# A change to a kernel

A Trainium2 kernel in raw Bass for eight cores. Each change is traced through the code before it is run; then its result is given, and at the end why.

## The inputs

From the reference program:

~~~python
D_MODEL = 1024
BATCH = 8
SEQ = 2048
DEPTH = 1
DEC_BATCH = 128
DEC_SEQ = 8
PAST_LEN = 16384
PAGE_SIZE = 128
D_A = D_MODEL
D_B = D_MODEL
K_A = 3
K_B = 31
PLE_DIM = 256
EPS = 1e-6
LN_EPS = 1e-5
SPLITS = [D_A, 2 * D_A, 3 * D_A, 4 * D_A,
          4 * D_A + D_B, 4 * D_A + 2 * D_B, 4 * D_A + 3 * D_B,
          4 * D_A + 3 * D_B + D_MODEL]
D_IN = 4 * D_A + 3 * D_B + 2 * D_MODEL
kernel_name = "hybrid_shortconv_conformer_conv_decoder_step"
def setup_inputs(seed: int = 0) -> dict:
    key = jax.random.key(seed)
    ks = jax.random.split(key, 24)
    f32 = jnp.float32
    def nrm(k, shape, scale):
        return jax.random.normal(k, shape, f32) * scale
    return {
        "x_prompt": nrm(ks[0], (BATCH, SEQ, D_MODEL), 1.0),
        "x_sample": nrm(ks[1], (DEC_BATCH, DEC_SEQ, D_MODEL), 1.0),
        "state_conv_a": nrm(ks[2], (DEPTH, DEC_BATCH, K_A - 1, D_A), 1.0),
        "state_conv_b": nrm(ks[3], (DEPTH, DEC_BATCH, K_B - 1, D_B), 0.5),
        "p_prompt": nrm(ks[4], (DEPTH, BATCH, SEQ, PLE_DIM), 1.0),
        "p_sample": nrm(ks[5], (DEPTH, DEC_BATCH, DEC_SEQ, PLE_DIM), 1.0),
        "g_mix": 1.0 + nrm(ks[6], (DEPTH, D_MODEL), 0.02),
        "w_in": nrm(ks[7], (DEPTH, D_MODEL, D_IN), D_MODEL ** -0.5),
        "w_conv_a": nrm(ks[8], (DEPTH, K_A, D_A), K_A ** -0.5),
        "w_out_a": nrm(ks[9], (DEPTH, D_A, D_MODEL), D_A ** -0.5),
        "w_conv_b": nrm(ks[10], (DEPTH, K_B, D_B), K_B ** -0.5),
        "b_conv_b": nrm(ks[11], (DEPTH, D_B), 0.02),
        "ln_g": 1.0 + nrm(ks[12], (DEPTH, D_B), 0.02),
        "ln_b": nrm(ks[13], (DEPTH, D_B), 0.02),
        "w_out_b": nrm(ks[14], (DEPTH, D_B, D_MODEL), D_B ** -0.5),
        "w_o": nrm(ks[15], (DEPTH, D_MODEL, D_MODEL), D_MODEL ** -0.5),
        "w_pe": nrm(ks[16], (DEPTH, PLE_DIM, D_MODEL), PLE_DIM ** -0.5),
        "g_ple": 1.0 + nrm(ks[17], (DEPTH, D_MODEL), 0.02),
        "w_pg": nrm(ks[18], (DEPTH, D_MODEL, D_MODEL), D_MODEL ** -0.5),
        "g_final": 1.0 + nrm(ks[19], (D_MODEL,), 0.02),
    }
~~~

## The kernel

This version passes the check below. Parts that the changes do not touch are left out, as marked.

~~~python
import contextlib
import numpy as np
import concourse.bass as bass
import concourse.mybir as mybir
from concourse.bass_utils import run_bass_kernel_spmd
F32 = mybir.dt.float32
BF16 = mybir.dt.bfloat16
AF = mybir.ActivationFunctionType
ALU = mybir.AluOpType
D = 1024
NCH = 8
EPS = 1e-6
LN_EPS = 1e-5
NTOK = 2176
NTB = 1152
V_GMIX, V_GPLE, V_BCONV, V_LNG, V_LNB = 0, 8, 16, 24, 32
V_WCA = 40
NV = 64
BLOCKS = [
    dict(row0=0, t0=0, wb=288, pb=256),
    dict(row0=1152, t0=512, wb=512, pb=512),
]
NP = 512
# ... lines 24 to 35 stand in the diff
NTA = 5
BORDER = [7, 0, 1, 2, 3, 4, 5, 6]
# ... lines 38 to 51 left out
        self.bi, self.row0, self.wb, self.pb = bi, blk["row0"], blk["wb"], blk["pb"]
        self.sw = self.wb - self.pb
        self.U = NP // self.pb
        self.uw = 2 * self.wb
        self.n = self.U * self.wb
        self.N = 2 * self.n
        self.last = bi == len(BLOCKS) - 1
        self.nt = self.N // 128
# ... lines 60 to 62 left out
    def pcols(self, a):
        return a[:, :, 0:self.pb]
    def scols(self, a):
        return a[:, :, self.pb:self.wb]
# ... lines 67 to 82 left out
class Queue:
    def __init__(self, e, sems, tally, done):
        self.e, self.sems, self.tally, self.done, self.seen = e, sems, tally, done, {}
    def wait_ge(self, *steps):
        for step in steps:
            if step is not None:
                sem, n = self.tally.value(step)
                if self.seen.get(sem, 0) < n:
                    self.seen[sem] = n
                    self.e.wait_ge(self.sems[sem], n)
    def inc(self, *steps):
        self.tally.mark(self.done, 1, steps)
        return self.sems[self.done], 1
    def landed(self, sem, *steps):
        self.tally.mark(sem, 16, steps)
        return self.sems[sem], 16
# ... lines 99 to 111 left out
class Steps:
    def __init__(self, q, tally):
# ... lines 114 to 123 stand in the diff
    out_proj = out_res = out_turn = emb = emb_act = emb_act_half = emb_add = final_scale = last_add = last_scale = state_out = nothing
def walk(v):
    left, weights = v.left, v.tally.weights
    blocks = [Block(i) for i in range(len(BLOCKS))]
    count = dict(unit=0, stat=0, pair=0, tmp=0, wdif=0)
    pairs = [0, 1, 2, 3]
    def new(what):
# ... lines 131 to 137 left out
    def emptied(un, *steps):
        left["ps", un[1]] = left["ps", un[1] + 1] = steps
    ring = dict(nl=0, nd=0, done=set())
# ... lines 141 to 146 left out
    def wuse(nm, j, c0=0):
        t = len(v.used)
        v.used.append((nm, c0, j))
        if weights:
            if t >= ring["nl"]:
                pump(NRING)
            assert t < ring["nl"] and weights[t] == (nm, c0, j)
        return t
    def wfree(t, *steps):
        left["ring", t % NRING] = steps
        ring["done"].add(t)
        while ring["nd"] in ring["done"]:
            ring["nd"] += 1
        pump()
# ... lines 161 to 187 left out
    def stat(src, after, half=False, sink=None):
# ... lines 189 to 201 left out
    def do_block(B):
        bi, U, nt, last = B.bi, B.U, B.nt, B.last
        nxt = [] if last else blocks[bi + 1].tiles
        count["tmp"] = count["wdif"] = 0
        ntmp = TW // B.uw
        def talloc():
            return new("tmp") % ntmp
        def tleft(t, *steps):
            left["tmp", t] = steps
        def product8(un, t, u, sis=(0, 1), src="u"):
            for si in sis:
                v.product(B, un, t, src, u, si)
        def proj(t, u, src="u"):
# ... lines 215 to 217 left out
        def halves(t, src, u, un):
            for si in range(2):
                for q in range(2):
# ... lines 221 to 227 stand in the diff
        def mm(un):
            return "mm", un[0], 1
# ... lines 230 to 241 left out
        def glu(j, u, bv, bg):
            t = talloc()
            v.glu(B, j, u, bv, bg, t)
            done = "glu", B.bi, j, u
            tleft(t, done)
# ... lines 247 to 263 stand in the diff
            if j == 0:
                v.square_sum(B, j, p, None)
# ... lines 266 to 274 left out
        def layer_stats():
# ... lines 276 to 344 left out
        def weight_sums(c0, ja, jb):
            ca, cb = c0 if type(c0) is tuple else (c0, c0)
            ta, tb = wuse("in", ja, ca), wuse("in", jb, cb)
            i = new("wdif") % 2
            d = ("wx" if ca != cb else "wd", i)
            v.weight_sums(B, (c0, ja), ta, tb, d)
            gw[c0, ja] = ta, tb, d
        def seven(key, keep, evac, fill, mid, order=(1, 0)):
# ... lines 353 to 386 left out
        def seven_gates(c0, ja, jb, fill, mid):
            ga, gb = tget(c0 == 8 or ja == 7), tget(c0 == 8 or jb == 7)
            key = c0, ja
# ... lines 390 to 399 left out
        def glu_late(j):
            t = wuse("in", j, 5)
            bg = proj(t, 0)
            wfree(t, mm(bg))
            glu(j, 0, held2[j], bg)
# ... lines 405 to 412 stand in the diff
            bh, bc = proj(th, 0), proj(tc, 0)
            short_s(j, 0, bh, bc)
            wfree(th, mm(bh))
# ... lines 416 to 419 left out
            def fill():
# ... lines 421 to 429 left out
            def mid(end):
# ... lines 431 to 472 left out
        tg, tah, ready = {}, {}, {}
# ... lines 474 to 595 left out
        def emb(ti, split=False):
# ... lines 597 to 618 left out
        if bi == 0:
# ... lines 620 to 687 left out
            turn(7, 5)
            half(0, 1, [0])
# ... lines 690 to 697 stand in the diff
            v.glu_out(B, 0)
# ... lines 699 to 704 left out
            v.glu_out(B, 1)
# ... lines 706 to 711 stand in the diff
            v.half_sums(B, 0)
# ... lines 713 to 723 left out
        for j in range(2, NCH):
# ... lines 725 to 734 stand in the diff
            if j < 5:
                v.half_sums(B, (0, 1, 3)[j - 2])
        flush(pend_taps)
        if bi:
            lru = [0, 2, 1, 3]
        else:
            flush(pend_sums)
            conv(6)
            c = count["pair"]
            lru = [pairs[(c + i) % 4] for i in range(4)]
# ... lines 745 to 755 stand in the diff
            tmp_to_pool(left, B, i)
# ... lines 757 to 764 left out
        use_pairs(*o0)
# ... lines 766 to 771 stand in the diff
        use_pairs(1)
# ... lines 773 to 844 left out
        got = out_proj(1)
# ... lines 846 to 875 left out
    for B in blocks:
        do_block(B)
def tmp_to_pool(left, B, i):
    key = "own", (i // 2 if B.U == 2 else i)
    left[key] = left.get(key, ()) + left.get(("tmp", i), ())
def emit(nc, tally):
    def din(name, shape):
        return nc.dram_tensor(name, shape, F32, kind="ExternalInput").ap()
    def dout(name, shape):
        return nc.dram_tensor(name, shape, F32, kind="ExternalOutput").ap()
# ... lines 886 to 897 stand in the diff
    vecs_d = din("vecs", [128, NV])
    gfin_d = din("gfin", [128, D])
    gmix_d = din("gmix", [128, D])
    y_d = dout("y", [NTOK, D])
# ... lines 902 to 912 stand in the diff
        idb = sb("idb", [128, 128], BF16)
        onesf = sb("onesf", [128, 32], F32)
# ... lines 915 to 920 left out
        uT = sb("uT", [128, NCH, NTB], BF16)
        yaT = sb("yaT", [128, NCH, NTB], BF16)
# ... lines 923 to 931 stand in the diff
        pT = regb[:, 2 * D:2 * D + 2 * NTB].rearrange("p (q t) -> p q t", t=NTB)
# ... lines 933 to 943 stand in the diff
        xs = [xsa[:, D * i:D * i + D] for i in range(NXS)]
# ... lines 945 to 954 left out
        pgo = [t[:, 12 * HMAX:12 * HMAX + D] for t in (xsb, mis)]
# ... lines 956 to 958 left out
        tmp = sb("tmp", [128, TW], F32)
# ... lines 960 to 963 left out
        vkeeps = [sb(f"vkeep{i}", [128, 2, 64], F32)[:] for i in range(3)]
        skeep = sb("skeep", [128, NCH, 34], F32)
        ps = st.enter_context(nc.psum_tensor("ps", [128, 8, 512], F32))
        psb = ps.bitcast(BF16)
        sem = {nm: st.enter_context(nc.semaphore(nm)) for nm in SEMAPHORES}
        def pp(B, un):
            return ps[:, un[1]:un[1] + 2, 0:B.wb]
        def tmp_at(B, t):
            return tmp[:, B.uw * t:B.uw * t + B.uw]
# ... lines 973 to 984 left out
        def vcol(off, j=0):
            return vecs[:, off + j:off + j + 1]
# ... lines 987 to 990 left out
        def shifted(rows, w, step, n):
            return bass.AP(tensor=rows.tensor, offset=rows.offset, ap=[[NG * w, 32], [step, 4], [1, n]])
# ... lines 993 to 1016 left out
        class Tensor(Steps):
# ... lines 1018 to 1021 left out
            def turn(self, i, b):
                q = self.q
                q.wait_ge("idb", ("xo", i), *self.left.get(("ps", b), ()))
                for k in range(NCH):
                    mm = q.e.transpose(out=psb[:, b, k * 128:(k + 1) * 128], in_=xo[i % 4][:, k * 128:(k + 1) * 128],
                                       identity=idb[:])
                mm.then_inc(*q.inc(("turned", i)))
            def product(self, B, un, t, src, u, si, part=None):
                q, b = self.q, un[1] + si
                ks = range(NCH) if part is None else range(4 * part, 4 * part + 4)
                c0 = B.uw * u + B.wb * si
# ... lines 1033 to 1036 left out
                if src == "u":
                    q.wait_ge(*[("uT", B.bi, i) for i in range(c0 // 128, (c0 + B.wb + 127) // 128)])
                for k in ks:
                    if src != "u":
                        q.wait_ge((src, B.bi, k, u if src == "ya" else B.U - 1))
                    mm = q.e.matmul(ps[:, b, 0:B.wb], lhsT=ring[t % NRING][:, 128 * k:128 * k + 128],
                                    rhs=of[:, k, c0:c0 + B.wb], start=(k == 0), stop=(k == NCH - 1))
# ... lines 1044 to 1061 stand in the diff
                                                start=(st == 0), stop=(st == 1),
                                                tile_position=(0, 32 * cg), skip_group_check=True)
                    mm.then_inc(*q.inc(("cvr", bi, j, i), *([("cv", bi, j)] if i == len(parts) - 1 else [])))
            def layer_stats(self, B, un, lt):
                q, w = self.q, B.N // 4
                for i, (src, nm) in enumerate(((accs, "accs"), (accq, "accq"))):
                    q.wait_ge("onesf", (nm, B.bi, 7, 0), (nm, B.bi, 7, 1), *self.left.get(("ps", un[1] + i), ()))
# ... lines 1069 to 1073 left out
            def seven(self, B, at, p, b, wsrc, usrc, s, first):
                q, bi, wb = self.q, B.bi, B.wb
                c0 = wb * s
# ... lines 1077 to 1144 left out
        class Scalar(Steps):
            def begin(self):
# ... lines 1147 to 1150 left out
            def stat(self, k, src, after, half, sink):
                q = self.q
                of = {"x0": x0, "xs": xsh, "A": Abuf, "B": Bbuf}[src[0]][src[1]]
                to = junk if sink is None else xn[sink]
                q.wait_ge(*after, *(self.left.get("junk", ()) if sink is None else ()))
                if sink is not None:
                    q.wait_ge(*self.left.get(("us", 0), ()))
                q.e.activation(out=h2(to), in_=of, func=AF.Square, accum_out=ssq[:, k:k + 1]).then_inc(*q.inc(("sq", k)))
            def scale_x0(self, i, k, act):
# ... lines 1160 to 1164 left out
            def glu(self, B, j, u, bv, bg, t):
                q = self.q
# ... lines 1167 to 1193 stand in the diff
                if j == 0:
                    q.wait_ge(*self.left.get("accq", ()))
# ... lines 1196 to 1198 left out
                to = tmp_at(B, t) if type(t) is int else tile(B, t)
                q.wait_ge(*self.left.get(("tmp", t) if type(t) is int else t[0:2], ()))
                q.e.activation(out=to[:, 0:B.n], in_=cbuf[:, j, r0:r0 + B.n], func=AF.Square) \
                    .then_inc(*q.inc(("cc", B.bi, j, p)))
            def layer_stats(self, B, un, lt):
                q, w, bi = self.q, B.N // 4, B.bi
                t = tile(B, lt)
                tm, tv, ts = t[:, 0:w], t[:, w:2 * w], t[:, 2 * w:4 * w]
# ... lines 1207 to 1306 left out
        class Vector(Steps):
# ... lines 1308 to 1316 left out
            def scale_x0(self, i, k, act):
# ... lines 1318 to 1324 left out
            def turn(self, i, b):
                q = self.q
                q.wait_ge("vecs", ("turned", i))
                q.e.tensor_tensor(out=uT[:, :, 128 * i:128 * i + 128],
                                  in0=psb[:, b, :].rearrange("p (k t) -> p k t", t=128),
                                  in1=vecs[:, V_GMIX:V_GMIX + 8].unsqueeze(2).to_broadcast([128, NCH, 128]),
                                  op=ALU.mult).then_inc(*q.inc(("uT", 0, i)))
            def glu(self, B, j, u, bv, bg, t):
                q, gj, v = self.q, 8 * B.bi + j, j % 2
                tg, pv, keep = B.two(tmp_at(B, t)), pp(B, bv), vkeeps[j % 3]
                q.wait_ge(("mm", bv[0], 1), ("glu.t", B.bi, j, u))
# ... lines 1336 to 1344 stand in the diff
                                               op0=ALU.add, op1=ALU.mult)
# ... lines 1346 to 1354 stand in the diff
                if B.last:
                    one = q.e.scalar_tensor_tensor(
# ... lines 1357 to 1378 stand in the diff
                if j == 0:
                    return
# ... lines 1381 to 1384 left out
                q.e.tensor_tensor(out=accs[:, cols], in0=cbuf[:, 0, cols] if j == 1 else accs[:, cols],
                                  in1=cbuf[:, j, cols], op=ALU.add).then_inc(*q.inc(("accs", bi, j, p)))
# ... lines 1387 to 1389 left out
            def layer_stats(self, B, un, lt):
# ... lines 1391 to 1395 left out
            def short_s(self, B, j, u, bh, bc, t):
# ... lines 1397 to 1401 left out
                one = q.e.tensor_tensor(out=B.rows(sext[:, :, 1:1 + NPOS], u), in0=B.split(pc), in1=B.split(th), op=ALU.mult)
# ... lines 1403 to 1433 left out
            def branch_z(self, B, j, u, bz, bb, t):
                q, tz = self.q, B.two(tmp_at(B, t))
                q.wait_ge(("mm", bb[0], 1), ("zs", B.bi, j, u))
                q.e.tensor_tensor(out=tz, in0=pp(B, bb), in1=tz, op=ALU.mult).then_inc(*q.inc(("z", B.bi, j, u)))
            def half_sums(self, B, k):
# ... lines 1439 to 1442 left out
                q.wait_ge(*[("uT", B.bi, i) for i in range(B.nt)], *self.left.get(("us", 1 - B.bi), ()))
# ... lines 1444 to 1446 left out
            def weight_sums(self, B, key, ta, tb, d):
                q = self.q
                name = "gw", B.bi, *key
                d0, d1, d2 = dif[d[0]][d[1]]
# ... lines 1451 to 1457 stand in the diff
                q.e.tensor_tensor(out=W[:, 0:512], in0=W[:, 512:D], in1=W[:, 0:512], op=ALU.subtract) \
                    .then_inc(*q.inc((*name, 2)))
                q.wait_ge((*name, 1))
                q.e.tensor_tensor(out=d2, in0=A[:, 512:D], in1=d1, op=ALU.subtract).then_inc(*q.inc((*name, 3)))
            def seven_plus(self, B, at, n, to, b, kp):
                q, wb = self.q, B.wb
# ... lines 1464 to 1534 left out
            def last_add(self, B, ti, be, c):
                q, Bt, At = self.q, Bbuf[ti % 2], Abuf[ti % 2]
                for h in range(2):
# ... lines 1538 to 1541 left out
                    q.e.scalar_tensor_tensor(out=Bt[:, h], in0=Bt[:, h], scalar=0.5, in1=At[:, h],
                                             op0=ALU.mult, op1=ALU.add).then_inc(*q.inc(("E", B.bi, ti, h)))
            def last_scale(self, B, ti, c):
                q, Bt = self.q, Bbuf[ti % 2]
                q.wait_ge(("E", B.bi, ti, 1), ("sq", c + 1))
                q.e.tensor_tensor(out=Bt[:, 1], in0=Bt[:, 1], in1=gfin[:, 512:1024], op=ALU.mult).then_inc(*q.inc(("lg", 1)))
                q.wait_ge(("lr",))
                q.e.scalar_tensor_tensor(out=Bt[:, 0], in0=Bt[:, 0], scalar=rsd[:, c:c + 1], in1=gfin[:, 0:512],
                                         op0=ALU.mult, op1=ALU.mult).then_inc(*q.inc(("lg", 0)))
        class Pool(Steps):
            def identity(self):
                q = self.q
                q.wait_ge("onesf")
                q.e.affine_select(out=idb[:], in_=onesf[:, 0:1].to_broadcast([128, 128]), pattern=[[1, 128]], compare_op=ALU.is_equal, fill=0.0,
                                  base=0, channel_multiplier=-1).then_inc(*q.inc("idb"))
# ... lines 1557 to 1563 stand in the diff
                q, f = self.q, 4.0 if half else 1.0
                q.wait_ge(("sq", k))
                q.e.tensor_scalar(out=msq[:, k:k + 1], in0=ssq[:, k:k + 1], scalar1=f / D, scalar2=f * EPS,
                                  op0=ALU.mult, op1=ALU.add).then_inc(*q.inc(("msq", k)))
# ... lines 1568 to 1588 stand in the diff
                q.wait_ge(("ln.m", B.bi), ("ln.r", B.bi))
                q.e.tensor_tensor(out=t[:, 3 * w:4 * w], in0=t[:, 0:w], in1=t[:, 2 * w:3 * w], op=ALU.mult) \
                    .then_inc(*q.inc(("ln.x", B.bi)))
            def short_in(self, B, j):
                q = self.q
                q.wait_ge(("keep", 0, j) if B.bi else "halo", *self.left.get("sext", ()))
                one = q.e.tensor_copy(out=sext[:, 6:8, 0:1], in_=halo_s[:, j, :].unsqueeze(2))
                if B.sw:
                    q.wait_ge("hista")
                    one = q.e.tensor_copy(out=sexts[:, 0:32], in_=hista[:, j, :])
                one.then_inc(*q.inc(("sx", B.bi, j)))
            def short_keep(self, B, j):
                q = self.q
                sk = skeep[:, j, :].rearrange("p (s w) -> p s w", s=2)
                to = sk[:, :, 0:1] if B.last else halo_s[:, j, :].unsqueeze(2)
                q.wait_ge(("s", B.bi, j, B.U - 1), ("sx", B.bi, j))
                one = q.e.tensor_copy(out=to, in_=sext[:, 6:8, NPOS:NPOS + 1])
                if B.sw:
                    one = q.e.tensor_copy(out=sk[:, :, 1:17], in_=sexts[:, 128:160].rearrange("p (s w) -> p s w", s=2))
                one.then_inc(*q.inc(("keep", B.bi, j)))
            def last_weight(self, B, nm, k):
                q = self.q
                to, src = {"wo": (wo_t, w_o), "wpe": (wpe_t, w_pe)}[nm]
# ... lines 1612 to 1632 left out
        class Sync(Steps):
            def x0_in(self, i):
                q = self.q
                sem_ = f"x0_{i}" if i < NXS + 4 else "xs0"
                q.e.dma_start(out=x0[i], in_=h2(x_d[128 * i:128 * i + 128, :])).then_inc(*q.landed(sem_, ("x0", i)))
            def begin(self):
# ... lines 1639 to 1642 left out
                q.e.dma_start(out=hista[:], in_=sa_d).then_inc(*q.landed("hista", "hista"))
            def load_x0(self, i):
                self.q.wait_ge(("sq", 0), ("xo", 0))
                self.x0_in(i)
            def load_x(self, u, slot, row):
                q = self.q
                q.wait_ge(*self.left.get(("xs", slot), ()))
# ... lines 1650 to 1678 stand in the diff
                q.wait_ge(("ln.x", bi))
                q.e.dma_start(out=lnd[bi].rearrange("q (g w) -> g q w", g=4),
                              in_=tile(B, lt)[0:128:32, 2 * w:4 * w].rearrange("p (q w) -> p q w", q=2)) \
                    .then_inc(*q.landed("lnw", ("lnw", bi)))
                q.wait_ge(("lnw", bi))
                for u in range(B.U):
                    for i, dst in enumerate((accs, accq)):
                        q.e.dma_start(out=B.rng(dst, u),
                                      in_=lnd[bi][i:i + 1, B.uw * u:B.uw * u + B.uw].to_broadcast([128, B.uw])) \
                            .then_inc(*q.landed(f"ln{i}{u}", ("ln", bi, u, i)))
# ... lines 1689 to 1710 left out
            def load_gmix(self, B, gm):
                q = self.q
                q.wait_ge(*self.left.get(gm[0:2], ()))
                q.e.dma_start(out=tile(B, gm)[:, 0:D], in_=gmix_d).then_inc(*q.landed("gmix", "gmix"))
            def transpose_next(self, B, what, ti, to):
                q, i = self.q, ti % 2
                if what == "uT":
                    q.wait_ge(("xn", ti))
                    q.e.dma_start_transpose(out=uT[:, :, 128 * ti:128 * ti + 128], in_=xn[i]) \
                        .then_inc(*q.landed(f"tr{i}", ("uT", 1, ti)))
                else:
                    q.wait_ge(("xb", B.bi, ti, 1), *self.left.get(("u2", i), ()))
                    q.e.dma_start_transpose(out=u2Ts[i][:], in_=xb[i]).then_inc(*q.landed(f"u2{i}", ("u2T", B.bi, ti)))
            def final_scale(self, B, ti, k):
                q, row0 = self.q, B.tiles[ti]
                q.wait_ge(("D", B.bi, ti))
                q.e.dma_start(out=h2(y_d[row0:row0 + 128, :]), in_=Bbuf[ti % 2]) \
# ... lines 1728 to 1734 stand in the diff
                q.e.dma_start(out=sk_d, in_=skeep[:]).then_inc(*q.landed("sk", "sk"))
            def last_scale(self, B, ti, c):
                q, row0 = self.q, B.tiles[ti]
                q.wait_ge(("lg", 0))
                q.e.dma_start(out=y_d[row0:row0 + 128, 0:512], in_=Bbuf[ti % 2][:, 0]).then_inc(*q.landed("yl0", ("yl", 0)))
            def end(self):
                n0, n1 = ntiles
                self.q.wait_ge(("yl", 0), ("yl", 1), "sk", "hist", *[("ko", 8 + j) for j in range(5, 8)],
# ... lines 1743 to 1757 left out
        def _(e):
            sp = Sync(Queue(e, sem, tally, "sp_done"), tally)
            walk(sp)
            sp.end()
# ... lines 1762 to 1768 stand in the diff
           g_mix, w_in, w_conv_a, w_out_a, w_conv_b, b_conv_b, ln_g, ln_b,
           w_out_b, w_o, w_pe, g_ple, w_pg, g_final):
# ... lines 1771 to 1786 left out
    cv = np.zeros((2, NCH, 8, 4, 4, NG, 8, 4), np.float32)
    for st, sh, pi, po in np.ndindex(2, 4, 8, 8):
# ... lines 1789 to 1792 left out
    cv = cv.reshape(2, NCH, 128, D)
    def tiled(w):
        w = f(w)
        n = w.shape[1] // 128
        return np.ascontiguousarray(w.reshape(8, 128, n, 128).transpose(2, 1, 0, 3)).reshape(n, 128, D)
    gfin, gmix = [np.ascontiguousarray(np.broadcast_to(f(g)[None, :], (128, D)))
                        for g in (g_final, g_mix[0])]
    gord = (128 * np.arange(8)[:, None] + np.arange(128).reshape(NG, 4).T.reshape(1, 128)).reshape(D)
    cols = np.arange(9 * D)
# ... lines 1802 to 1808 stand in the diff
    in_maps = []
    for c in range(NC):
# ... lines 1811 to 1815 left out
        m["pT"] = np.ascontiguousarray(np.concatenate([p_prompt[0, c], ps_], axis=0)[rows].T).reshape(2, 128, NTOK)
        sa = state_conv_a[0, s0:s0 + 16]
# ... lines 1818 to 1824 stand in the diff
    res = run_bass_kernel_spmd(_CACHE["nc"], in_maps, core_ids=list(range(NC)))
    R = res.results
# ... lines 1827 to 1830 left out
    def sk(c):
        return R[c]["sk"].transpose(1, 0, 2).reshape(D, 2, 17)
    nca_p = np.stack([sk(c)[:, :, 0].T for c in range(NC)], axis=0)[None]
# ... lines 1834 to 1840 stand in the diff
    out = (y_prompt, y_sample, nca_p, ncb_p, nca_s, ncb_s)
    return tuple(np.ascontiguousarray(o, dtype=np.float32) for o in out)
~~~

## The check

Each version is built for the chip and then run in the instruction-level simulator with its race detector on. The run must end, and the outputs must be finite and agree with the reference within bounds. A version can fail by a data race, a semaphore race, a deadlock, NaN or inf, wrong values, a read of memory that it has not written, or a refusal by the build. The simulator fills memory that was never written with NaN and refuses most reads of bytes that still belong to an earlier tile. The race detector takes semaphore waits and drains, with what follows from them, as order. Queue order serves between TensorE's matmuls and transposes, except in the row-tile case below; on another engine it does not order a compute instruction's write after an earlier compute instruction's read, whatever the distance. It also counts as data races, when nothing orders them, two engines on one PSUM bank and 32-partition quadrant, reads included; two matmuls from different row tiles of one tiling mode into one bank and quadrant; and two Pool instructions in which different Q7 cores both read or both write the same 16 partitions, the cores being counted from each operand's start partition. A wait on an engine's compute instruction covers its earlier compute instructions. Most reads of SBUF or PSUM bytes last written under another tensor's name are refused, padding included.

## Change 1, to the kernel above

~~~diff
--- before.py
+++ after.py
@@ -24,12 +24,11 @@
 NPOS = 128
 HV = 4
 WP = HV + NPOS
-WS = 5 * 16
 NG = 32
 NRING = 14
 NXS = 4
 TW = 6 * D
-RP, RS = NG * WP, NG * WS
+RP, RS = NG * WP, 2 * NG * 16
 SEXT0 = 6 * D
 HMAX = NTB // 2
 XT0 = 2 * HMAX
@@ -114,10 +113,10 @@
         self.q, self.tally, self.left, self.used = q, tally, {}, []
     def nothing(self, *a, **k):
         pass
-    begin = identity = load_x0 = fill = stat = scale_x0 = turn = load_weight = load_x = sample_hist = nothing
+    begin = identity = load_x0 = fill = stat = scale_x0 = turn = load_weight = load_cw = zero_cw = load_x = sample_hist = nothing
     last_weight = gate_weight_in = gate_weight_scale = gate_weight_load = nothing
     scale_next = transpose_next = load_gmix = load_gfin = load_p = carry_state = drain = nothing
-    product = glu = glu_out = conv = conv_out = square_sum = layer_stats = layer_spread = nothing
+    product = glu = glu_out = conv = conv_out = conv_bias = square_sum = layer_stats = layer_spread = nothing
     short_in = short_s = short_tap0 = short_taps = short_gate = short_keep = branch_z = nothing
     half_sums = weight_sums = seven = seven_copy = seven_plus = seven_gate = seven_silu = seven_mul = nothing
     norm = norm_silu = silu_z = yb_mul = gate_tanh = merge = merge_sum = nothing
@@ -221,7 +220,7 @@
                     v.product(B, un, t, src, u, si, q)
                     if (si, q) != (1, 1):
                         yield
-        pend_taps, pend_sums, pend_fin = [], [], []
+        pend_taps, pend_sums, pend_fin, pend_bias = [], [], [], []
         def flush(work):
             while work:
                 work.pop(0)()
@@ -247,17 +246,23 @@
             emptied(bv, done)
             emptied(bg, ("glu.t", B.bi, j, u))
         def conv(j):
-            t = wuse("cv", j), wuse("cw", j)
+            t = wuse("cv", j)
             parts = [palloc()] + ([palloc()] if B.sw else [])
             v.conv(B, j, t, parts)
-            for ti in t:
-                wfree(ti, ("cv", bi, j))
-            ts = talloc() if B.sw else None
-            v.conv_out(B, j, parts, ts)
+            wfree(t, ("cv", bi, j))
+            if j + 2 < NCH:
+                v.load_cw(B, j + 2)
+            ts, tm = talloc() if B.sw else None, []
+            while j == NCH - 1 and len(tm) < U:
+                tm = [t for t in tm if t != ntmp - 1] + [talloc()]
+            v.conv_out(B, j, parts, tm, ts)
             for i, un in enumerate(parts):
-                emptied(un, ("ca", bi, j, i))
+                emptied(un, ("ta", bi, j, i))
+            for t in tm:
+                tleft(t, ("tb", bi, j, 0))
             if B.sw:
-                tleft(ts, ("tb", bi, j, 1))
+                tleft(ts, ("c", bi, j))
+            pend_bias.append(lambda: v.conv_bias(B, j, ts))
             for p in range(2):
                 pend_sums.append(lambda *a, p=p: square_sum(j, p, *a))
         def square_sum(j, p, take=None):
@@ -405,8 +410,8 @@
             v.glu_out(B, j)
         def short_pair(j, filler):
             flush(pend_taps)
+            weight_sums((3, 0), j, j)
             flush(pend_sums)
-            weight_sums((3, 0), j, j)
             v.short_in(B, j)
             use_pairs(1 if j > 1 else 0, 3)
             th, tc = wuse("in", j, 2), wuse("in", j, 1)
@@ -690,8 +695,10 @@
             turn(8, 7)
             half(0, 1, [1])
             pump(NRING)
-            v.sample_hist(0)
-            v.sample_hist(1)
+            for j in range(2):
+                v.zero_cw(B, j, ())
+                v.load_cw(B, j)
+                v.sample_hist(j)
             half(3, 0)
             first_free(0)
             first_glu(0, 1)
@@ -706,6 +713,9 @@
             count["pair"] = 0
         else:
             use_pairs(3, 0, 1, 2)
+            for j in range(2):
+                v.zero_cw(B, j, [left["u2", (blocks[0].nt - 1) % 2][0]])
+                v.load_cw(B, j)
             for j in range(4, NCH):
                 left["c", j] = (("y", 0, blocks[0].nt - (1 if j < 6 else 2)),)
             glu_proj(0)
@@ -725,10 +735,12 @@
             if bi:
                 use_pairs(0)
                 glu_late(j)
+                flush(pend_bias)
                 short_pair(j, value(j + 1) if j < NCH - 1 else gate_gen(0))
                 continue
             conv(j - 2)
             glu_proj(j)
+            flush(pend_bias)
             short_chunk(j)
             if j + 1 < NCH:
                 v.sample_hist(j + 1)
@@ -745,11 +757,14 @@
         use_pairs(*lru)
         if not bi:
             gate_plain(0)
-        flush(pend_sums)
+            flush(pend_bias)
+            flush(pend_sums)
         gate_plain(1)
+        flush(pend_bias)
         if not bi:
             v.half_sums(B, 2)
         weight_sums(7, 2, 3)
+        flush(pend_sums)
         use_pairs(*(lru[0:2] if U == 2 else lru[2:3]))
         conv(7)
         for i in range(ntmp):
@@ -766,6 +781,7 @@
         touch(*o0)
         queue(("a", 0))
         rest()
+        flush(pend_bias)
         mids = [lambda f=f: f(tget) for f in pend_sums]
         pend_sums.clear()
         gates("a", 7, 2, 3, ("a", 1), mids=mids)
@@ -886,12 +902,12 @@
     x_d = din("x", [NTOK, D])
     pT_d = din("pT", [2, 128, NTOK])
     sa_d = din("sa", [128, NCH, 32])
-    sb_d = din("sb", [D, 512])
+    sb_d = din("sb", [NCH, 128, RS])
     w_in = din("w_in", [9 * NCH, 128, D])
     w_oa = din("w_oa", [NCH, 128, D])
     w_ob = din("w_ob", [NCH, 128, D])
     w_cv = din("w_cv", [NCH, 128, D])
-    w_cw = din("w_cw", [NCH, 128, D])
+    w_cw = din("w_cw", [NCH, 32, D])
     w_o = din("w_o", [D, D])
     w_pg = din("w_pg", [D, D])
     w_pe = din("w_pe", [256, D])
@@ -902,11 +918,11 @@
     vk_d = dout("vk", [D, 2, 16])
     vs_d = dout("vs", [D, 2, 64])
     sk_d = dout("sk", [128, NCH, 34])
-    hist_d = dout("hist", [D, 512])
+    hist_d = dout("hist", [D, RS // 2])
     vd = [nc.dram_tensor(f"vd{i}", [NCH, 8, 128, WP], BF16).ap() for i in range(2)]
     lnd = [nc.dram_tensor(f"lnd{i}", [2, Block(i).N], F32).ap() for i in range(2)]
     wpgd = nc.dram_tensor("wpgd", [NCH, 128, D], BF16).ap()
-    vsd = nc.dram_tensor("vsd", [NCH, 8, 128, WS], BF16).ap()
+    vsd = nc.dram_tensor("vsd", [NCH, 128, RS], BF16).ap()
     with contextlib.ExitStack() as st:
         def sb(name, shape, dt):
             return st.enter_context(nc.sbuf_tensor("t_" + name, shape, dt))
@@ -923,9 +939,10 @@
         cbuf = sb("cbuf", [128, NCH, NTB], F32)
         cbufb = cbuf.bitcast(BF16)
         ring = [sb(f"ring{i}", [128, D], BF16) for i in range(NRING)]
-        reg = sb("reg", [128, RP + RS], F32)
+        reg = sb("reg", [128, ((NCH + 2) * D + 2 * NTB) // 2], F32)
         regb = reg.bitcast(BF16)
         R = [regb[:, RP * i:RP * (i + 1)] for i in range(2)]
+        cw = [regb[:, 2 * (RP + RS) + D * i:2 * (RP + RS) + D * (i + 1)] for i in range(2)]
         Rs = [regb[:, 2 * RP + RS * i:2 * RP + RS * (i + 1)] for i in range(2)]
         wpg_t = regb[:, 2 * D + 2 * NTB:(NCH + 2) * D + 2 * NTB].rearrange("p (k m) -> p k m", m=D)
         wpe_t = regb[:, 0:2 * D].rearrange("p (k m) -> p k m", m=D)
@@ -933,11 +950,11 @@
         wo_t = cbufb[:, :, NTB:NTB + D]
         AB = [cbuf[:, 2 * i:2 * i + 2, 0:512] for i in range(4)]
         Abuf, Bbuf = AB[0:2], AB[2:4]
-        vta = sb("vt", [128, 2 * 8 * (WP + WS)], BF16)
+        vta = sb("vt", [128, 2 * 1536], BF16)
         vtf = [vta[:, 8 * WP * i:8 * WP * (i + 1)].rearrange("p (s w) -> p s w", s=8) for i in range(2)]
         vt = [t[:, :, HV:WP] for t in vtf]
-        vts = [vta[:, 16 * WP + 8 * WS * i:16 * WP + 8 * WS * (i + 1)] for i in range(2)]
-        vth, vtn = [[t[:, a:b].rearrange("p (s w) -> p s w", s=8) for t in vts] for a, b in ((0, 512), (512, 640))]
+        vtn = [vta[:, 16 * WP + 128 * i:16 * WP + 128 * (i + 1)] for i in range(2)]
+        halo_v = sb("halo_v", [128, NCH, 8, HV], BF16)
         sexts = sb("sexts", [128, 160], F32)[:]
         xsa = sb("xs", [128, NXS * D], F32)
         xsb = xsa.bitcast(BF16)
@@ -1044,18 +1061,18 @@
                 if ks[-1] == NCH - 1:
                     mm.then_inc(*q.inc(("mm", un[0], si)))
             def conv(self, B, j, t, parts):
-                q, bi, w_ = self.q, B.bi, [ring[i % NRING] for i in t]
-                q.wait_ge(("w", t[0]), ("w", t[1]), ("R", bi, j))
+                q, bi, w_ = self.q, B.bi, [ring[t % NRING], cw[j % 2]]
+                q.wait_ge(("w", t), ("cw", bi, j), ("R", bi, j))
                 for i, un in enumerate(parts):
                     if i:
                         q.wait_ge(("Rs", bi, j))
                     q.wait_ge(*self.left.get(("ps", un[1]), ()), *self.left.get(("ps", un[1] + 1), ()))
-                    src, wr, first, n = ((R[j % 2], WP, HV, NPOS), (Rs[j % 2], WS, 16, 16))[i]
+                    src, n = ((R[j % 2], NPOS), (Rs[j % 2], 16))[i]
                     for k in range(8):
                         for st in range(2):
                             for cg in range(4):
                                 g = 8 * cg + k
-                                c0 = wr * g + (0, first)[i] + (0 if i else first) - st * (16 if i else 1)
+                                c0 = RS // 2 * st + 16 * g if i else WP * g + HV - st
                                 o = ps[32 * cg:32 * cg + 32, un[1], 32 * k:32 * k + n] if i else \
                                     ps[32 * cg:32 * cg + 32, un[1] + k // 4, n * (k % 4):n * (k % 4) + n]
                                 mm = q.e.matmul(o, lhsT=w_[st][:, 32 * g:32 * g + 32], rhs=src[:, c0:c0 + n],
@@ -1167,27 +1184,18 @@
                 q.wait_ge(("mm", bg[0], 1), *self.left.get(("tmp", t), ()))
                 q.e.activation(out=B.two(tmp_at(B, t)), in_=pp(B, bg), func=AF.Tanh, scale=0.5) \
                     .then_inc(*q.inc(("glu.t", B.bi, j, u)))
-            def conv_out(self, B, j, parts, ts):
-                q = self.q
-                for i, un in enumerate(parts):
-                    q.wait_ge(("tb", B.bi, j, i))
-                    c = cbuf[:, j, 0:B.N].rearrange("p (s n) -> p s n", s=2 * B.U)
-                    end = [("c", B.bi, j)] if i == len(parts) - 1 else []
-                    if i == 0:
-                        for u in range(2):
-                            src = ps[:, un[1]:un[1] + 2, :].rearrange("p b (x a l) -> p a (b x) l", a=8, l=32)
-                            to = c[:, B.U * u:B.U * u + B.U, 0:B.pb].rearrange("p s (a x l) -> p s a x l", x=4, l=32)
-                            for h in range(B.U):
-                                na = 4 // B.U
-                                a0 = 4 * u + na * h
-                                q.e.activation(out=to[:, h], in_=src[:, a0:a0 + na], func=AF.Identity, scale=0.5,
-                                               bias=vcol(V_BCONV, j)) \
-                                    .then_inc(*q.inc(*([("ca", B.bi, j, 0), *end] if (u, h) == (1, B.U - 1) else [])))
-                    else:
-                        src = ps[:, un[1], 0:256].rearrange("p (s a l) -> p s a l", s=4, l=32)[:, :, :, 0:16]
-                        to = c[:, :, B.pb:B.wb].rearrange("p s (a l) -> p s a l", l=16)
-                        q.e.activation(out=to, in_=src, func=AF.Identity, scale=0.5, bias=vcol(V_BCONV, j)) \
-                            .then_inc(*q.inc(("ca", B.bi, j, 1), *end))
+            def conv_bias(self, B, j, ts):
+                q = self.q
+                c = cbuf[:, j, 0:B.N].rearrange("p (s n) -> p s n", s=2 * B.U)
+                q.wait_ge(("tb", B.bi, j, 0))
+                q.e.activation(out=B.pcols(c), in_=B.pcols(c), func=AF.Identity, scale=0.5, bias=vcol(V_BCONV, j)) \
+                    .then_inc(*q.inc(*([] if B.sw else [("c", B.bi, j)])))
+                if B.sw:
+                    q.wait_ge(("tb", B.bi, j, 1))
+                    src = tmp_at(B, ts)[:, 256:512].rearrange("p (s a l) -> p s a l", s=4, l=32)[:, :, :, 0:16]
+                    to = B.scols(c).rearrange("p s (a l) -> p s a l", l=16)
+                    q.e.activation(out=to, in_=src, func=AF.Identity, scale=1.0, bias=vcol(V_BCONV, j)) \
+                        .then_inc(*q.inc(("c", B.bi, j)))
             def square_sum(self, B, j, p, t):
                 q, r0 = self.q, B.n * p
                 q.wait_ge(("c", B.bi, j))
@@ -1336,9 +1344,7 @@
                 if gj >= 2:
                     q.wait_ge(("vd", gj - 2))
                     if gj - 2 < NCH:
-                        q.wait_ge(("vdh", gj - 2))
-                    if B.sw:
-                        q.wait_ge(("vsd", gj - 2))
+                        q.wait_ge(("vh", gj - 2))
                 if B.bi:
                     q.wait_ge(*self.left.get(("wd", j % 2), ()))
                 one = q.e.scalar_tensor_tensor(out=B.rows(vt[v], u), in0=B.split(tg), scalar=1.0, in1=B.split(pv),
@@ -1346,9 +1352,6 @@
                 if gj >= 3:
                     q.wait_ge(("ko", gj - (3 if j >= 3 else (2, 2, 5)[j])))
                 if B.sw:
-                    q.e.scalar_tensor_tensor(
-                        out=vts[v][:, 512 + 64 * u:576 + 64 * u].rearrange("p (s n) -> p s n", s=2), in0=B.scols(tg), scalar=1.0,
-                        in1=B.scols(pv), op0=ALU.add, op1=ALU.mult)
                     one = q.e.scalar_tensor_tensor(
                         out=keep[:, u, :].rearrange("p (s n) -> p s n", s=2), in0=B.scols(tg), scalar=1.0,
                         in1=B.scols(pv), op0=ALU.add, op1=ALU.mult)
@@ -1357,22 +1360,32 @@
                         out=keep[:, :, 0:16].rearrange("p s (a n) -> p s a n", n=4), in0=B.split(tg)[:, :, :, NPOS - 4:],
                         scalar=1.0, in1=B.split(pv)[:, :, :, NPOS - 4:], op0=ALU.add, op1=ALU.mult)
                 one.then_inc(*q.inc(("glu", B.bi, j, u)))
-            def conv_out(self, B, j, parts, ts):
+            def conv_out(self, B, j, parts, tm, ts):
                 q, bi = self.q, B.bi
-                sides = []
-                for i, un in enumerate(parts):
-                    if i == 0:
-                        got, mid = ps[:, un[1]:un[1] + 2, :], cbuf[:, j, 0:1024]
-                        q.wait_ge(("cvr", bi, j, 0), *self.left.get(("c", j), ()))
+                mid = [tmp[:, B.uw * tm[0]:B.uw * tm[0] + 1024] if tm else cbuf[:, j + 1, 0:1024]]
+                q.wait_ge(("cvr", bi, j, 0), *self.left.get(("c", j), ()))
+                for key in [("tmp", t) for t in tm] or [("c", j + 1)]:
+                    q.wait_ge(*self.left.get(key, ()))
+                q.e.transpose(out=mid[0], in_=ps[:, parts[0][1]:parts[0][1] + 2, :]).then_inc(*q.inc(("ta", bi, j, 0)))
+                if B.sw:
+                    mid.append(tmp_at(B, ts)[:, 0:256])
+                    q.wait_ge(("cvr", bi, j, 1), *self.left.get(("tmp", ts), ()))
+                    q.e.transpose(out=mid[1], in_=ps[:, parts[1][1], 0:256]).then_inc(*q.inc(("ta", bi, j, 1)))
+                c = B.pcols(cbuf[:, j, 0:B.N].rearrange("p (s n) -> p s n", s=2 * B.U))
+                q.wait_ge(("ta", bi, j, 0))
+                for a in range(B.U):
+                    if B.U == 2:
+                        src = mid[0].rearrange("p (k x s a c) -> p a (x s) k c", k=8, x=4, a=2, c=4)[:, a]
+                        to = c[:, :, NPOS * a:NPOS * a + NPOS].rearrange("p s (x l) -> p x s l", x=4)
                     else:
-                        got, mid = ps[:, un[1], 0:256], tmp_at(B, ts)[:, 0:256]
-                        q.wait_ge(("cvr", bi, j, 1), *self.left.get(("tmp", ts), ()))
-                    sides.append((got, mid))
-                    q.e.transpose(out=mid, in_=got).then_inc(*q.inc(("ta", bi, j, i)))
-                for i, (got, mid) in enumerate(sides):
-                    q.wait_ge(("ta", bi, j, i))
-                    q.e.transpose(out=got, in_=mid.rearrange("p (k x c) -> p x k c", k=8, c=4)) \
-                        .then_inc(*q.inc(("tb", bi, j, i)))
+                        src = mid[0].rearrange("p (k x c) -> p x k c", k=8, c=4)
+                        to = cbuf[:, j, 0:B.N].rearrange("p (h x l) -> p x h l", x=4, l=32)
+                    one = q.e.transpose(out=to, in_=src)
+                one.then_inc(*q.inc(("tb", bi, j, 0)))
+                if B.sw:
+                    q.wait_ge(("ta", bi, j, 1))
+                    q.e.transpose(out=tmp_at(B, ts)[:, 256:512], in_=mid[1].rearrange("p (k x c) -> p x k c", k=8, c=4)) \
+                        .then_inc(*q.inc(("tb", bi, j, 1)))
             def square_sum(self, B, j, p, t):
                 q, bi = self.q, B.bi
                 cols = slice(B.n * p, B.n * p + B.n)
@@ -1451,7 +1464,7 @@
                 A, W = ring[ta % NRING], ring[tb % NRING]
                 q.wait_ge(("w", ta), ("w", tb), *self.left.get(d, ()))
                 if d[0] == "wd":
-                    q.wait_ge(*[("vd", 8 * B.bi + i) for i in (6, 7)], *[("vdh", i) for i in (6, 7) if not B.bi])
+                    q.wait_ge(*[("vd", 8 * B.bi + i) for i in (6, 7)], *[(nm, i) for nm in ("vh", "vsd") for i in (6, 7) if not B.bi])
                 q.e.tensor_tensor(out=d0, in0=W[:, 0:512], in1=A[:, 0:512], op=ALU.subtract).then_inc(*q.inc((*name, 0)))
                 q.wait_ge((*name, 0))
                 q.e.tensor_tensor(out=d1, in0=W[:, 512:D], in1=d0, op=ALU.subtract).then_inc(*q.inc((*name, 1)))
@@ -1557,7 +1570,7 @@
             def load_weight(self, t, key):
                 q, k = self.q, t % NRING
                 nm, c0, j = key
-                src = w_in[c0 * NCH + j, :, :] if nm == "in" else {"oa": w_oa, "ob": w_ob, "cv": w_cv, "cw": w_cw}[nm][j, :, :]
+                src = w_in[c0 * NCH + j, :, :] if nm == "in" else {"oa": w_oa, "ob": w_ob, "cv": w_cv}[nm][j, :, :]
                 q.wait_ge(*self.left.get(("ring", k), ()))
                 q.e.dma_start(out=ring[k][:, :], in_=src).then_inc(*q.landed(f"ring{k}", ("w", t)))
             def stat(self, k, src, after, half, sink):
@@ -1568,21 +1581,32 @@
                 q.wait_ge("mhalf", ("msq", k))
                 q.e.tensor_tensor(out=rsd[:, k:k + 1], in0=msq[:, k:k + 1], in1=mhalf[:, 0:1], op=ALU.pow) \
                     .then_inc(*q.inc(("rsd", k)))
+            def zero_cw(self, B, j, after):
+                q = self.q
+                q.wait_ge(*after)
+                q.e.memset(cw[j], 0.0).then_inc(*q.inc(("cwz", B.bi, j)))
+            def load_cw(self, B, j):
+                q = self.q
+                q.wait_ge(*[("cv", B.bi, j - 2) if j >= 2 else ("cwz", B.bi, j)])
+                q.e.dma_start(out=cw[j % 2][0:128:4, :], in_=w_cw[j]).then_inc(*q.landed(f"cw{j % 2}", ("cw", B.bi, j)))
             def sample_hist(self, j):
                 q = self.q
-                if j >= 2:
-                    q.wait_ge(("vsd", j - 2))
-                q.e.dma_start(out=vts[j % 2][:, 0:512], in_=sb_d[128 * j:128 * j + 128, :]) \
-                    .then_inc(*q.landed(f"vts{j % 2}", ("vtsh", j)))
+                q.e.dma_start(out=vsd[j], in_=sb_d[j]).then_inc(*q.landed(f"vts{j % 2}", ("vtsh", j)))
             def glu_out(self, B, j):
                 q, gj = self.q, 8 * B.bi + j
-                keep, hist = vkeeps[j % 3][:, :, 0:64 if B.sw else 16], vts[j % 2][:, 0:512]
+                keep, v = vkeeps[j % 3][:, :, 0:64 if B.sw else 16], j % 2
+                if B.bi:
+                    q.wait_ge(("vd", gj - 2), ("vh", j), *self.left.get(("wd", 0), ()), *self.left.get(("wd", 1), ()))
+                    q.e.tensor_copy(out=vtf[v][:, :, 0:HV], in_=halo_v[:, j]).then_inc(*q.inc(("vh", gj)))
                 q.wait_ge(("glu", B.bi, j, B.U - 1))
+                if not B.bi:
+                    q.e.tensor_copy(out=halo_v[:, j], in_=vt[v][:, :, NPOS - HV:]).then_inc(*q.inc(("vh", gj)))
                 q.e.tensor_scalar(out=keep, in0=keep, scalar1=0.5, scalar2=None, op0=ALU.mult).then_inc(*q.inc(("vk", gj)))
                 if B.sw:
-                    q.wait_ge(("vtsh", j))
-                    q.e.tensor_scalar(out=hist, in0=hist, scalar1=2.0, scalar2=None, op0=ALU.mult) \
-                        .then_inc(*q.inc(("vt2", j)))
+                    q.wait_ge(("vk", gj))
+                    if j >= 2:
+                        q.wait_ge(("vsd", j - 2))
+                    q.e.tensor_copy(out=vtn[v], in_=vkeeps[j % 3].rearrange("p s n -> p (s n)")).then_inc(*q.inc(("vn", j)))
             def layer_stats(self, B, un, lt):
                 q, w = self.q, B.N // 4
                 t = tile(B, lt)
@@ -1650,29 +1674,24 @@
                 q.e.dma_start(out=xs[slot], in_=x_d[row:row + 128, :]).then_inc(*q.landed(f"xs{slot}", ("x", u)))
             def glu_out(self, B, j):
                 q, bi, v = self.q, B.bi, j % 2
-                gj, h0 = 8 * bi + j, HV if bi else 0
-                q.wait_ge(("vtz", v), ("glu", bi, j, B.U - 1))
-                q.e.dma_start(out=vd[bi][j, :, :, h0:].rearrange("s p w -> p s w"), in_=vtf[v][:, :, h0:]) \
-                    .then_inc(*q.landed(f"vd{v}", ("vd", gj)))
-                if not B.last:
-                    q.e.dma_start(out=vd[bi + 1][j, :, :, 0:HV].rearrange("s p w -> p s w"), in_=vt[v][:, :, NPOS - HV:]) \
-                        .then_inc(*q.landed(f"vdh{v}", ("vdh", gj)))
+                gj = 8 * bi + j
+                q.wait_ge(("vh", gj) if bi else ("vtz", v), ("glu", bi, j, B.U - 1))
+                q.e.dma_start(out=vd[bi][j].rearrange("s p w -> p s w"), in_=vtf[v]).then_inc(*q.landed(f"vd{v}", ("vd", gj)))
                 if B.sw:
-                    q.wait_ge(("vt2", j))
-                    for (a, b), part in (((0, 64), vth[v]), ((64, 80), vtn[v])):
-                        q.e.dma_start(out=vsd[j, :, :, a:b].rearrange("s p w -> p s w"), in_=part) \
-                            .then_inc(*q.landed(f"vsd{v}", *([("vsd", gj)] if a else [])))
+                    q.wait_ge(("vn", j), ("vtsh", j))
+                    new = vsd[j].rearrange("(a b s) (h g n) -> s h b g a n", a=8, b=4, h=2, n=16)[3, 0]
+                    for c4 in range(4):
+                        q.e.dma_start(out=new[c4], in_=vtn[v][32 * c4:32 * c4 + 32, :].rearrange("p (s n) -> p s n", s=8)) \
+                            .then_inc(*q.landed(f"vsd{v}", *([("vsd", gj)] if c4 == 3 else [])))
                 q.wait_ge(("vk", gj))
                 q.e.dma_start(out=(vs_d if B.sw else vk_d)[128 * j:128 * j + 128, :, :],
                               in_=vkeeps[j % 3][:, :, 0:64 if B.sw else 16]).then_inc(*q.landed(f"vk{j % 3}", ("ko", gj)))
                 q.wait_ge(("vd", gj), *self.left.get(("R", v), ()))
-                if bi:
-                    q.wait_ge(("vdh", j))
                 q.e.dma_start(out=R[v][:, HV - 1:RP], in_=shifted(vd[bi][j], WP, 1, RP - HV + 1)) \
                     .then_inc(*q.landed(f"R{v}", ("R", bi, j)))
                 if B.sw:
                     q.wait_ge(("vsd", gj))
-                    q.e.dma_start(out=Rs[v][:, 0:RS - 48], in_=shifted(vsd[j], WS, 16, RS - 48)) \
+                    q.e.dma_start(out=Rs[v], in_=vsd[j]) \
                         .then_inc(*q.landed(f"Rs{v}", ("Rs", bi, j)))
             def layer_spread(self, B, lt):
                 q, w, bi = self.q, B.N // 4, B.bi
@@ -1728,7 +1747,7 @@
                     .then_inc(*q.landed(f"y{ti % 2}", ("y", B.bi, ti)))
             def carry_state(self):
                 q = self.q
-                q.e.dma_start(out=hist_d, in_=sb_d).then_inc(*q.landed("hist", "hist"))
+                q.e.dma_start(out=hist_d.rearrange("(j p) n -> j p n", p=128), in_=sb_d[:, :, 0:RS // 2]).then_inc(*q.landed("hist", "hist"))
             def state_out(self):
                 q = self.q
                 q.wait_ge(("keep", 0, 7), ("keep", 1, 7))
@@ -1762,7 +1781,7 @@
 SEMAPHORES = ["pe_done", "act_done", "dve_done", "pool_done", "vecs", "hista", "lnw", "gfin", "gmix", "pT", "sk",
               "hist"] + [f"ring{i}" for i in range(NRING)] + [f"xs{i}" for i in range(NXS)] + \
     [f"{nm}{i}" for nm in ("x0_", "wo", "wpg") for i in range(8)] + [f"vk{i}" for i in range(3)] + \
-    [f"{nm}{i}" for nm in ("vts", "wpe", "pgs", "pgo", "ln0", "ln1", "vd", "vdh", "vsd", "R", "Rs", "tr", "u2", "y", "yl")
+    [f"{nm}{i}" for nm in ("vts", "cw", "wpe", "pgs", "pgo", "ln0", "ln1", "vd", "vsd", "R", "Rs", "tr", "u2", "y", "yl")
      for i in range(2)]
 _CACHE = {}
 def kernel(x_prompt, x_sample, state_conv_a, state_conv_b, p_prompt, p_sample,
@@ -1802,7 +1821,7 @@
     for q in (4, 5):
         cols[q * D:q * D + D] = q * D + gord
     ginv = np.argsort(gord)
-    shared = dict(w_in=tiled(w_in[0][:, cols]), w_oa=tiled(w_out_a[0]), w_ob=tiled(w_out_b[0]), w_cv=cv[0], w_cw=cv[1],
+    shared = dict(w_in=tiled(w_in[0][:, cols]), w_oa=tiled(w_out_a[0]), w_ob=tiled(w_out_b[0]), w_cv=cv[0], w_cw=np.ascontiguousarray(cv[1].reshape(NCH, 32, 4, D)[:, :, 0]),
                   w_o=f(w_o[0]), w_pg=f(w_pg[0]), w_pe=f(w_pe[0]), vecs=vecs, gfin=gfin, gmix=gmix)
     rows = token_rows()
     inv = np.argsort(rows)
@@ -1818,7 +1837,11 @@
         m["sa"] = np.ascontiguousarray(sa.transpose(2, 1, 0).reshape(8, 128, 32).transpose(1, 0, 2))
         sb_ = np.zeros((16, 32, D), np.float32)
         sb_[:, 2:] = state_conv_b[0, s0:s0 + 16]
-        m["sb"] = np.ascontiguousarray(sb_.reshape(16, 4, 8, D).transpose(3, 2, 1, 0)[gord]).reshape(D, 512)
+        hv = sb_.reshape(16, 4, 8, D).transpose(3, 2, 1, 0)[gord].reshape(NCH, 4, NG, 8, 4, 16).transpose(0, 3, 1, 4, 2, 5)
+        hs = np.zeros((NCH, 8, 4, 4, 2, NG, 16), np.float32)
+        hs[:, :, :, :, 0] = hv[:, :, :, [1, 2, 3, 0]]
+        hs[:, :, :, 0, 1] = hv[:, :, :, 0]
+        m["sb"] = hs.reshape(NCH, 128, RS)
         in_maps.append(m)
     if "nc" not in _CACHE:
         _CACHE["nc"] = build_program()
@@ -1834,7 +1857,8 @@
     nca_s = np.concatenate([sk(c)[:, :, 1:].transpose(2, 1, 0) for c in range(NC)], axis=0)[None]
     ncb_p = np.stack([R[c]["vk"][ginv].reshape(D, 8, 4).transpose(2, 1, 0).reshape(32, D)[2:] for c in range(NC)], axis=0)[None]
     def nb(c):
-        h = R[c]["hist"][ginv].reshape(D, 8, 4, 16).transpose(3, 2, 1, 0).reshape(16, 32, D)[:, 10:]
+        h = R[c]["hist"].reshape(NCH, 8, 4, 4, NG, 16)[:, :, :, [3, 0, 1, 2]].transpose(0, 2, 4, 1, 3, 5)
+        h = h.reshape(D, 8, 4, 16)[ginv].transpose(3, 2, 1, 0).reshape(16, 32, D)[:, 10:]
         v = R[c]["vs"][ginv].reshape(D, 8, 16).transpose(2, 1, 0)
         return np.concatenate([h, v], axis=1)
     ncb_s = np.concatenate([nb(c) for c in range(NC)], axis=0)[None]
~~~

### Trace

1. Hunks in the diff's order.
- Constants: `WS` goes; `RS` falls from 2560 to 1024.
- `Steps`: no-ops `load_cw`, `zero_cw`, `conv_bias`; new list `pend_bias`.
- `conv(j)`: one ring weight, `load_cw(B, j + 2)`, `tm` and `ts` tmp tiles, frees on `ta`, `tb`, `c`.
- `short_pair`, startup, block-1 start, main loop, tail: `weight_sums` moved, `zero_cw`/`load_cw` calls, flushes of `pend_bias`.
- DRAM: `sb`, `w_cw`, `vsd` reshaped; `hist` declared as `[D, RS // 2]`.
- SBUF: `reg` resized, `cw` in it, `vta` 3072 wide, `vtn`, `halo_v`.
- PE `conv`: `cw[j % 2]`, new `c0`. ACT: `conv_bias`. DVE: `glu` waits, `conv_out`, `weight_sums` waits.
- Pool: `zero_cw`, `load_cw`, `sample_hist`, `glu_out`. Sync: `glu_out`, `carry_state`. Semaphores: `cw0/1` in, `vdh0/1` out. Host packing and unpacking.

2. Does `reg` hold all its views? It has (10·1024 + 2304)/2 = 6272 fp32, or 12544 bf16. `R` takes 0–8448, `Rs` 8448–10496, `cw` 10496–12544, `wpg_t` 4352–12544. All end inside. `cw` lies on k = 6 and 7 of `wpg_t`. In block 1, `zero_cw` waits on `left["u2", (blocks[0].nt - 1) % 2][0]`, the name for the last use of u2; the lines that load `wpg_t` again are left out, so the reverse direction cannot be tested.

3. Are all `cw` bytes written before PE reads them? The memset covers 128 partitions, the DMA covers `[0:128:4, :]` after `("cwz", bi, j)`, and `conv` waits `("cw", bi, j)`. For j = 2 the load waits `("cv", bi, 0)`, which followed the wait for load 0, so two loads never share `cw0` in flight. Rows 1–3 of each four keep the zeros. The cast to bf16 is issued from Pool, where the Trainium skill (DMA: Bandwidth & Descriptors) allows it. Closed.

4. Do the sample taps match? Before, partition shift sh read column group 1+sh for st=0 and sh for st=1. Now half 0 holds groups [1, 2, 3, 0], where shift 3 is overwritten by new values, and half 1 holds group 0 at shift 0 with zeros elsewhere. The host keeps only shift 0 of `cv[1]`; shifts 1–3 with st=1 would repeat groups 1–3 already read by st=0. `c0 = RS // 2 * st + 16 * g` reaches 512 + 496 + 16 = 1024. `nb` undoes the order with [3, 0, 1, 2]. Closed.

5. Scaling: `vtn` is copied from `keep` after the multiply by 0.5, history is no longer doubled, and the sample bias uses `scale=1.0`; the prompt stays unhalved in `vt` and uses 0.5. Consistent.

6. `conv_out` layout. PSUM partition is 32cg + 4po + c, column 128k + l. The first transpose gives column 128k + 32(l//32) + 4po + c. For U=1, x = (l//32, po) goes to po·128 + 32(l//32), which `"p (h x l) -> p x h l"` writes. For U=2, po = 2s + a, so row s of four and offset 128a, as the removed ACT copy had it. `tm` at j=7 needs 1024 columns: block 0 takes two neighbours of 576 (tile 9 cannot be the first), block 1 one of 1024. The sample part uses columns 0–512 of a 576-wide tile. Closed.

7. Is the scratch `cbuf[:, j + 1]` overwritten too early? At j+1 the final write waits `("ta", bi, j + 1, 0)`, a later DVE instruction than the reader of that scratch, and a wait on it covers earlier ones. PSUM is freed at `ta`, and the last PSUM read is the first transpose. Closed.

8. Bias and sums: `conv_bias` waits `tb`, its last op marks `c`, `square_sum` waits `c`. In the loop, conv(j-2) queues a bias, `glu_proj(j)` follows, then the flush; ten tmp tiles cover that gap. No cycle shows in printed lines.

9. Halo and keep. Block 0 copies `vt` to `halo_v`, and DVE waits `vh` of gj−2 for gj up to 9. Block 1 writes `vtf[:, :, 0:HV]` after `vd` of gj−2 and both `wd` releases, and Sync waits `vh`. The new Pool read of `vkeeps` for `vtn` is covered: Sync waits `("vn", j)` before it issues the `ko` DMA on which DVE waits. `vtn` reuse waits `vsd` of j−2, the total of four DMAs. Closed.

10. `sample_hist(j)`. Before, for j ≥ 2, it waited `("vsd", j - 2)`. Now it only does `q.e.dma_start(out=vsd[j], in_=sb_d[j]).then_inc(*q.landed(f"vts{j % 2}", ("vtsh", j)))`. The destination is private to j, so the buffer needs no wait. The semaphore does: j and j+2 share `vts{j % 2}`. Values: `("vtsh", 1)` is vts1 ≥ 16, `("vtsh", 3)` is vts1 ≥ 32. Question: is load 3 issued only after load 1 has been seen complete?

11. Test at j = 2 of the main loop, which issues `sample_hist(3)`. Sync's wait on `("vtsh", 1)` stands in `glu_out(B, 1)`, after the `vd` DMA and before the `vsd`, `ko`, `R` and `Rs` DMAs of j=1. Pool would need a wait that follows from one of those, or one that shows load 1 complete. In this iteration `conv(0)` gives `load_cw(B, 2)`, which waits `cv` of 0: `R`, `Rs` of j=0, issued in Sync's earlier `glu_out`. Pool's `glu_out` for j=2 would wait `vsd` of 0. DVE's glu for gj=2 waits `vd` and `vh` of 0; from gj=3 it waits `ko` of gj−3. All reach j−2 at most, one short of the j−1 that is needed.

12. A middle trip, j = 5: `sample_hist(6)` follows `sample_hist(4)` on vts0. Pool has seen `cv` of 3 and `vsd` of 3; DVE `ko` of 2. Nothing printed carries `vtsh` of 4. The last trip, j = 6, issues load 7 with 5 open in the same way. The call for j=2 is in left-out lines; loads 0 and 1 are issued with no wait.

13. Can Pool's queue order close it? The Trainium skill's page on DMA states that two DMAs on one queue are not ordered in completion, and that when two in flight share a semaphore, a wait can be met by the later one's early engine increments. Each posts sixteen +1 writes, so vts1 ≥ 16 may be reached with increments of load 3 mixed in, unless something orders load 3 after load 1. Sync would then write its new rows into `vsd[1]`, and read it, while load 1 may still be writing. An unseen Sync load between the calls, awaited by Pool, could order them; no printed line does so.

14. Removed waits elsewhere: DVE's wait on `vsd` of gj−2 guarded the old `vts` write, which is gone. `vdh` went with its DMA. `weight_sums` gained `vh` and `vsd` for 6 and 7, which cover the `vtn` bytes under `wd`. `vsd` rows are overwritten only after `vn` and `vtsh`.

15. Weighing. Layout, scale, space, halo and `cw` order hold. The remaining fault is the dropped wait in `sample_hist`: loads j and j+2 increment one semaphore with nothing printed ordering the second after the wait on the first. A detector that takes only waits and drains, with what follows from them, as order should report it as a semaphore race before any wrong value appears. The doubt lies in left-out lines that might order it. The forecast is a semaphore race on `vts0` or `vts1`.

Verdict before the run: it fails with a semaphore race (chance of passing: 33 in 100).

### Result

The version failed with a semaphore race.

~~~text
SemaphoreRace: Pool (I-10095) increments semaphore 157:vts0 from 16 to 32 and is not ordered after SP (I-10810)'s wait for it >= 16, which can be met by Pool (I-10061) (incremented it to 16) and also by this update: on hardware the wait may pass after either.
~~~

## Trying a fix

Steps 10 to 13 found this. The Pool update I-10095 raising vts0 from 16 to 32 is load 2; I-10061 is load 0; I-10810 is SP's wait for `("vtsh", 0)`. A repair must put load j after that wait. `("vsd", j - 2)` does, for both parities.

~~~diff
--- before.py
+++ after.py
@@ -1592,4 +1592,6 @@
             def sample_hist(self, j):
                 q = self.q
+                if j >= 2:
+                    q.wait_ge(("vsd", j - 2))
                 q.e.dma_start(out=vsd[j], in_=sb_d[j]).then_inc(*q.landed(f"vts{j % 2}", ("vtsh", j)))
             def glu_out(self, B, j):
~~~

SP issues the four `vsd` DMAs of j-2 only after its wait for `vtsh` of j-2, so Pool's restored wait orders load j after that wait. The new risk is a deadlock, because these DMAs now need `vn` from Pool's own `glu_out`; it stands where `vt2` stood, and the old kernel passed with the same wait. A fault in left-out lines, hidden by this first message, remains the larger doubt. Chance of passing: 77 in 100.

The patched version passed the check.

The pass confirms that the restored wait removes the race. It cures the fault and keeps the private `vsd[j]` and the rest of the change. Load j now also waits until the new rows of j − 2 have landed, so it cannot overlap those stores. That a repair must put load j after SP's wait was too strict: it would also be safe after the increments which that wait counted, as with a Pool wait for `("vtsh", j - 2)`. `load_cw` already has its wait on `("cv", B.bi, j - 2)`. That the wait cannot deadlock rested partly on left-out lines. The patched version was not run on a chip.

## Why change 1 failed

An increment that a wait for at least a count did not count is a race when it can help to meet the wait in place of a counted one and is ordered neither after the wait nor after the increments that the wait counted. Load 2 was ordered after neither SP's wait nor load 0's landing. Before the change, `q.wait_ge(("vsd", j - 2))` in `sample_hist` guarded the reuse of `vts`; for the shared semaphore, Pool's own wait for `("vtsh", j - 2)` in `glu_out` already ordered load j, and the change moved that wait to SP. The private `vsd[j]` removed only the first need.

A chip can be harmed: the Trainium skill's DMA page says that with two DMAs in flight on one semaphore, the later one's early increments can satisfy the wait. SP would then store new rows into, or read back, a `vsd[0]` still being filled.

The trace in hindsight. The forecast was right. Steps 10 to 13 decided it. Step 11 followed loads 1 and 3 on `vts1`; the message names `vts0`, loads 0 and 2, whose second call step 12 noted as left out.

Two slips, neither decisive. Step 12, "The last trip, j = 6": `range(2, NCH)` ends at 7; 6 is the last trip that loads. Step 11, "from gj=3 it waits `ko` of gj−3": for gj 8, 9 and 10 the code gives 6, 7 and 5.

Step 8's "ten tmp tiles cover that gap" rested on left-out lines. The patched version's pass, in the simulator, settles the doubts about layout, `cw` and tmp there.

To carry over. When a change gives each load its own destination and drops the reuse wait, check whether the loads still share a completion semaphore. If they do, and a wait asks for the earlier load's count alone, the next load must still be ordered after the consumer's wait on the earlier one, or after the earlier load's full completion.
